# Batched x·yᵀ kernel with hand-written semaphores: in-line identity construction and the PE loop's handshakes

A Trainium2 kernel in Tile, reviewed for correctness before it was run.

## The reference

~~~python
import numpy as np
def setup_inputs():
    batch, n_heads, seq_t, seq_s, channels = 8, 12, 512, 512, 64
    return {
        "x": np.random.randn(batch, n_heads, seq_t, channels).astype(np.float32),
        "y": np.random.randn(batch, n_heads, seq_s, channels).astype(np.float32),
    }
def reference(x: np.ndarray, y: np.ndarray) -> np.ndarray:
    return np.einsum('bhtc,bhsc->bhts', x, y).astype(np.float32)
import numpy as _np_drawn
_drawn = setup_inputs
def setup_inputs():
    _np_drawn.random.seed(105514959)
    return _drawn()
~~~

## The kernel before

This version failed with a data race:

~~~text
RaceCondition: Single-core race (core 0)
READ(ident_61) without proper synchronization with prior op WRITE(ident_61) which is Pool instruction #5, but this READ is only synchronized with Pool instructions through #4.
Prior Instruction I-251 :  PL Memset out=[dt.bfloat16@ident_61_set:[[128, 128], [1, 128]]] mode=Const constant=0 
Current Instruction I-252 :  PL TensorScalarAffineSelect out=[dt.bfloat16@ident_61_set:[[128, 128], [1, 128]]] in=[R[Pool_val_1065353216_253], dt.bfloat16@ident_61_set:[[128, 128], [1, 128]]] base=0 pattern=[[-1, 128]] channel_multiplier=1 compare_op=AluOpType.not_equal fill_value=nan 
~~~

~~~python
from contextlib import ExitStack
import concourse.bass as bass
import concourse.tile as tile
from concourse import bass_utils, mybir
from concourse._compat import with_exitstack
from concourse.masks import make_identity
@with_exitstack
def kernel_body(
    ctx: ExitStack,
    tc: tile.TileContext,
    x: bass.AP,
    y: bass.AP,
    out: bass.AP,
):
    nc = tc.nc
    B, H, T, C = x.shape
    _, _, S, _ = y.shape
    P = 128
    G = 4
    Q = P // G
    R = T // Q
    NG = B * H // G
    K = R // 2
    BODY = 6
    NL = 6
    NO = 4
    NT = 2
    fp32 = mybir.dt.float32
    bf16 = mybir.dt.bfloat16
    COPY = mybir.ActivationFunctionType.Copy
    assert C * 2 == P and S == T and R == 16 and NG % BODY == 0
    xv = x.rearrange("b h t c -> (b h t c)").rearrange("(g p n) -> g p n", p=P, n=R * C)
    yv = y.rearrange("b h t c -> (b h t c)").rearrange("(g p n) -> g p n", p=P, n=R * C)
    ov = out.rearrange("b h t s -> (b h t s)").rearrange("(g p n) -> g p n", p=P, n=R * S)
    sb = ctx.enter_context(tc.tile_pool(name="sb", bufs=1))
    ps = ctx.enter_context(tc.tile_pool(name="ps", bufs=1, space=bass.MemoryType.PSUM))
    ident = sb.tile([P, P], bf16)
    xs = sb.tile([P, NL, R * C], fp32)
    ys = sb.tile([P, NL, R * C], fp32)
    xb = sb.tile([P, NT, R * C], bf16)
    yb = sb.tile([P, NT, R, 2, C], bf16)
    xT = sb.tile([P, NT, K, P], bf16)
    yT = sb.tile([P, NT, G * Q, R], bf16)
    ot = sb.tile([P, NO, R, S], fp32)
    pt = ps.tile([P, 2, K, P], bf16)
    pm = ps.tile([P, 3, 2, S], fp32)
    sem = {}
    def S_(name):
        if name not in sem:
            sem[name] = tc.alloc_semaphore(name)
        return sem[name]
    def store_cuts(g):
        n = 4 if g in (0, NG - 1) else 1
        return [(i * R // n, (i + 1) * R // n) for i in range(n)]
    landed = [0] * NG
    for g in range(NG):
        landed[g] = 16 * sum(len(store_cuts(i)) for i in range(g % NO, g + 1, NO))
    with tc.tile_critical():
        for name in ("ident", "yb", "xb", "T", "y0", "y1", "x", "ma", "mv", "oa", "ov"):
            S_(name)
        for i in range(NL):
            S_(f"ldx{i}"), S_(f"ldy{i}")
        for i in range(NO):
            S_(f"st{i}")
        for i in range(2):
            S_(f"pt{i}")
        for i in range(3):
            S_(f"pm{i}")
        def load(g):
            i = g % NL
            if g >= NL:
                nc.sync.wait_ge(S_("y1"), g - NL + 1)
                nc.sync.wait_ge(S_("x"), g - NL + 1)
            nc.sync.dma_start(ys[:, i], yv[g]).then_inc(S_(f"ldy{i}"), 16)
            nc.sync.dma_start(xs[:, i], xv[g]).then_inc(S_(f"ldx{i}"), 16)
        for g in range(NL):
            load(g)
        done = 0
        for g in range(NG):
            o = ot[:, g % NO].rearrange("p r s -> p (r s)")
            for a, b in store_cuts(g):
                done += 1
                nc.sync.wait_ge(S_("oa"), done)
                nc.sync.wait_ge(S_("ov"), done)
                nc.sync.dma_start(ov[g][:, a * S:b * S], o[:, a * S:b * S]).then_inc(S_(f"st{g % NO}"), 16)
            if g + NL < NG:
                load(g + NL)
        for g in range(NG - NO, NG):
            nc.sync.wait_ge(S_(f"st{g % NO}"), landed[g])
        make_identity(nc, ident)
        nc.gpsimd.drain().then_inc(S_("ident"), 1)
        for g in range(NG):
            i, t = g % NL, g % NT
            nc.gpsimd.wait_ge(S_(f"ldy{i}"), 16 * (g // NL + 1))
            if g >= NT:
                nc.gpsimd.wait_ge(S_("y1"), g - NT + 1)
            nc.gpsimd.tensor_copy(
                yb[:, t], ys[:, i].rearrange("p (r c) -> p r c", c=C).unsqueeze(2).to_broadcast([P, R, 2, C])
            ).then_inc(S_("yb"), 1)
            nc.gpsimd.wait_ge(S_(f"ldx{i}"), 16 * (g // NL + 1))
            if g >= NT:
                nc.gpsimd.wait_ge(S_("x"), g - NT + 1)
            nc.gpsimd.tensor_copy(xb[:, t], xs[:, i]).then_inc(S_("xb"), 1)
        nc.gpsimd.sem_inc(S_("yb"), 1)
        nc.gpsimd.sem_inc(S_("xb"), 1)
        pe = nc.tensor
        def take(name, n=1):
            pe.wait_ge(S_(name), n)
            pe.sem_inc(S_(name), -n)
        def transposes(src, bank, signal):
            take(f"pt{bank}")
            for k in range(K):
                ins = pe.transpose(pt[:, bank, k], src(k), ident)
            ins.then_inc(S_(signal), 1)
        def prepare(i):
            t = i % NT
            take("yb")
            for half in range(2):
                transposes(
                    lambda k: yb[:, t, half * K + k].rearrange("p a c -> p (a c)"),
                    (3 * i + half) % 2, f"y{half}",
                )
                yield
            take("xb")
            transposes(lambda k: xb[:, t, k * P:(k + 1) * P], (3 * i + 2) % 2, "x")
            yield
        pe.wait_ge(S_("ident"), 1)
        for i in range(2):
            pe.sem_inc(S_(f"pt{i}"), 1)
        for i in range(3):
            pe.sem_inc(S_(f"pm{i}"), 1)
        for _ in prepare(0):
            pass
        with pe.Fori(0, NG // BODY):
            for i in range(BODY):
                t = i % NT
                steps = prepare(i + 1)
                take("T", 3)
                for k in range(K):
                    if k in (1, 3, 5):
                        next(steps)
                    m = (i * K + k) % 3
                    take(f"pm{m}")
                    for h in range(G):
                        for par in range(2):
                            ins = pe.matmul(
                                pm[h * Q:(h + 1) * Q, m, par, :],
                                xT[par * C:(par + 1) * C, t, k, h * Q:(h + 1) * Q],
                                yT[par * C:(par + 1) * C, t, h * Q:(h + 1) * Q].rearrange("c n k -> c (n k)"),
                                start=True, stop=True,
                            )
                    ins.then_inc(S_("ma" if k % 2 == 0 else "mv"), 1)
        def copy(eng, dst, src):
            if eng is nc.scalar:
                return eng.activation(dst, src, COPY)
            return eng.tensor_copy(dst, src)
        def evacuate(eng, g, j):
            t, bank = g % NT, (3 * g + j) % 2
            eng.wait_ge(S_(("y0", "y1", "x")[j]), g + 1)
            if j < 2:
                dst, src = yT[:, t, :, j * K:(j + 1) * K], pt[:, bank].rearrange("p k n -> p n k")
            else:
                dst, src = xT[:, t], pt[:, bank]
            copy(eng, dst, src).then_inc(S_(f"pt{bank}"), 1)
        for eng, mine, first, ready, stored in (
            (nc.vector, (0, 2), 1, "mv", "ov"),
            (nc.scalar, (1,), 0, "ma", "oa"),
        ):
            def prep(g, js):
                if g < NG:
                    for j in js:
                        evacuate(eng, g, j)
                        eng.drain().then_inc(S_("T"), 1)
            prep(0, mine)
            for g in range(NG):
                o = g % NO
                if g >= NO:
                    eng.wait_ge(S_(f"st{o}"), landed[g - NO])
                after = {2 * (j + (first == 0)): j for j in mine}
                cuts = [b for _, b in store_cuts(g)]
                for k in range(first, K, 2):
                    m = (g * K + k) % 3
                    eng.wait_ge(S_(ready), g * (K // 2) + k // 2 + 1)
                    copy(eng, ot[:, o, 2 * k:2 * k + 2], pm[:, m]).then_inc(S_(f"pm{m}"), 1)
                    if 2 * k + 2 in cuts or 2 * k + 4 in cuts:
                        eng.drain().then_inc(S_(stored), 1)
                    if k // 2 < 3 and k // 2 in mine:
                        prep(g + 1, (k // 2,))
_INS = ['x', 'y']
_OUTS = [((8, 12, 512, 512), 'float32')]
def kernel(**inputs):
    import numpy as _np
    import concourse.bacc as _bacc
    import concourse.tile as _tile
    from concourse import mybir as _mybir
    from concourse.bass_utils import run_bass_kernel_spmd as _run
    nc = _bacc.Bacc("TRN2", target_bir_lowering=False, num_devices=1)
    arrays, args = {}, []
    for name in _INS:
        a = _np.ascontiguousarray(inputs[name])
        if a.dtype.kind in "iu":
            a = a.astype(_np.int64)
        arrays[f"in_{name}_dram"] = a
        args.append(nc.dram_tensor(f"in_{name}_dram", a.shape, _mybir.dt.from_np(a.dtype), kind="ExternalInput").ap())
    for i, (shape, dtype) in enumerate(_OUTS):
        dt = _mybir.dt.from_np(_np.dtype(dtype))
        args.append(nc.dram_tensor(f"out_{i}_dram", shape, dt, kind="ExternalOutput").ap())
    with _tile.TileContext(nc) as tc:
        kernel_body(tc, *args)
    r = _run(nc, [arrays], core_ids=[0])
    got = tuple(r.results[0][f"out_{i}_dram"] for i in range(len(_OUTS)))
    return got[0]
~~~

## The change

The kernel computes `bhtc,bhsc->bhts` for 96 heads in 24 groups of four. Pool casts the inputs to bf16, PE transposes them and multiplies, and Vector and Scalar evacuate PSUM while SP streams loads and stores. The change replaces `make_identity` with an explicit memset and `affine_select`, with a semaphore wait between them. PE now waits for `ident` to reach 2, so that it starts transposing only after the finished identity is in SBUF.

~~~diff
--- before.py
+++ after.py
@@ -2,9 +2,8 @@
 import concourse.bass as bass
 import concourse.tile as tile
 from concourse import bass_utils, mybir
 from concourse._compat import with_exitstack
-from concourse.masks import make_identity
 @with_exitstack
 def kernel_body(
     ctx: ExitStack,
     tc: tile.TileContext,
@@ -86,10 +85,14 @@
             if g + NL < NG:
                 load(g + NL)
         for g in range(NG - NO, NG):
             nc.sync.wait_ge(S_(f"st{g % NO}"), landed[g])
-        make_identity(nc, ident)
-        nc.gpsimd.drain().then_inc(S_("ident"), 1)
+        nc.gpsimd.memset(ident, 0.0).then_inc(S_("ident"), 1)
+        nc.gpsimd.wait_ge(S_("ident"), 1)
+        nc.gpsimd.affine_select(
+            out=ident, in_=ident, compare_op=mybir.AluOpType.not_equal, fill=1.0, base=0,
+            pattern=[[-1, P]], channel_multiplier=1,
+        ).then_inc(S_("ident"), 1)
         for g in range(NG):
             i, t = g % NL, g % NT
             nc.gpsimd.wait_ge(S_(f"ldy{i}"), 16 * (g // NL + 1))
             if g >= NT:
@@ -123,9 +126,9 @@
                 yield
             take("xb")
             transposes(lambda k: xb[:, t, k * P:(k + 1) * P], (3 * i + 2) % 2, "x")
             yield
-        pe.wait_ge(S_("ident"), 1)
+        pe.wait_ge(S_("ident"), 2)
         for i in range(2):
             pe.sem_inc(S_(f"pt{i}"), 1)
         for i in range(3):
             pe.sem_inc(S_(f"pm{i}"), 1)
~~~

## The check

The check is the build for the chip, then a run in the instruction-level simulator with its race detector on. The run must end, and the outputs must be finite and agree with the reference within bounds. The ways it can end:

A. it passes
B. a data race: two accesses to the same memory (SBUF, PSUM or DRAM) that nothing orders, a PSUM bank conflict among them
C. a semaphore race: a wait that different increments can meet, or an increment or clear that is not ordered with a wait and can change what the wait sees
D. deadlock or hang: instructions wait on each other for ever, whether the build finds the cycle, the simulator stops, or the run times out
E. NaN or inf turns up in an output or on the way
F. wrong values: finite, but they differ from the reference by more than the check allows
G. a read of memory that was never written or still holds another tile's data, or an access out of bounds
H. the build refuses the kernel: no space, an operand or instruction that the hardware rules do not allow, or a check of the builder such as low-precision accumulation
I. the chip stops the program with an error

## The review, before the run

**Identity.** The memset increments `ident` to 1, Pool waits for 1, `affine_select` raises it to 2, and `pe.wait_ge(S_("ident"), 2)` follows. Both increments are needed and they are ordered. The reported race is closed.

**Space.** SBUF use is about 200.25 KiB per partition. PSUM is 2 banks for `pt` plus 6 for `pm`, all 8. Neither changes, and the old version already reached the simulator.

**Loads.** `load(g)` waits for `y1` and `x` to reach `g-NL+1`. Both follow PE reads that followed Pool's casts, so `xs`/`ys` slots and the `ld*` semaphores are reused safely.

**`yb`, `xb`.** Pool waits for `y1`/`x` at `g-NT+1` before it overwrites a slot. Safe.

**`xT`, `yT`.** The evacuation of group g+1 waits for a transpose signal that PE issues after all matmuls of g-1. Vector and Scalar write disjoint `k` columns of `yT`. Safe if overlap is judged by exact bytes.

**`pm`.** Use n takes bank n%3 and its evacuating engine returns it, so at most one token is out. The two `par` row tiles write different banks.

**`ot`, stores.** Groups 0 and 23 give four `oa` and four `ov` increments, the others one each, matching `store_cuts`. `landed` gives 16 per store, and `st3` ends at 16·9 = 144. Safe.

**Layout and numerics.** Row t = (p%32)·16 + 2k + par and column s = n·16 + r both match the output view. bf16 operands with a 64-term fp32 sum should be accurate enough.

**`T`.** Each group gives two increments from Vector and one from Scalar. PE takes 3, and no increment for the next group can arrive before that take.

**`pt` tokens, the least trusted place.** Transpose batch n = 3g + j uses bank n%2. PE takes one token per batch, and `evacuate` returns one.

PE runs `prepare(0)` and then `prepare(i + 1)` in each of 24 bodies, so groups 0 to 24. That is 75 batches: 38 takes of `pt0` and 37 of `pt1`.

Evacuations happen only under `if g < NG`, so for groups 0 to 23. That is 72 in all, 36 per bank. With one initial token each, `pt0` and `pt1` each receive 37. `pt0` is one short.

On the last trip with i = 5, `prepare(6)` stands for group 24:
- At k=1 it passes `take("yb")` through Pool's extra `sem_inc`. It takes the `pt0` token left by Scalar's evacuation of (23, j=1).
- At k=3 it takes the `pt1` token left by Vector's evacuation of (23, j=2).
- At k=5 the extra `xb` increment lets it through, and `transposes(...)` asks for `pt0` again. Only `evacuate(eng, 24, 0)` could return it, and `prep(24, …)` does nothing.

PE then stops before the matmuls k=5, 6, 7 of group 23. Vector waits on `mv` for k=5, Scalar on `ma` for k=6, and SP on `ov` for the third cut. Nothing can release them. The phantom group's `yb` and `xb` were balanced, but its third `pt` take was not.

**What might be reported earlier.** The final `nc.gpsimd.sem_inc(S_("yb"), 1)` and its `xb` twin are plain increments after copies that signal on completion. The Trainium skill's PSUM page says a sequencer-only increment can fire while engine work is in flight. The `xb` one follows the last copy with no wait or drain. A strict checker could say PE's late `xb` wait can be met by either increment. The negative `sem_inc` in `take` runs concurrently with Pool's next increments, another possible complaint. Both arithmetics are sound in the usual order of completion.

A 3%, B 8%, C 20%, D 62%, E 1%, F 2%, G 1%, H 2%, I 1%.

Forecast: D

## The result

The version failed with a semaphore race.

~~~text
SemaphoreRace: Pool (I-396) increments semaphore 101:yb from 1 to 2 and is not ordered after PE (I-804)'s wait for it >= 1, which can be met by Pool (I-386) (incremented it to 1) and also by this update: on hardware the wait may pass after either.
~~~

## The repair

A later version passed the same check. Against the failing version:

~~~diff
--- before.py
+++ after.py
@@ -55,7 +55,7 @@
     for g in range(NG):
         landed[g] = 16 * sum(len(store_cuts(i)) for i in range(g % NO, g + 1, NO))
     with tc.tile_critical():
-        for name in ("ident", "yb", "xb", "T", "y0", "y1", "x", "ma", "mv", "oa", "ov"):
+        for name in ("ident", "yb0", "yb1", "xb0", "xb1", "T", "y0", "y1", "x", "ma", "mv", "oa", "ov"):
             S_(name)
         for i in range(NL):
             S_(f"ldx{i}"), S_(f"ldy{i}")
@@ -99,13 +99,15 @@
                 nc.gpsimd.wait_ge(S_("y1"), g - NT + 1)
             nc.gpsimd.tensor_copy(
                 yb[:, t], ys[:, i].rearrange("p (r c) -> p r c", c=C).unsqueeze(2).to_broadcast([P, R, 2, C])
-            ).then_inc(S_("yb"), 1)
+            ).then_inc(S_(f"yb{t}"), 1)
             nc.gpsimd.wait_ge(S_(f"ldx{i}"), 16 * (g // NL + 1))
             if g >= NT:
                 nc.gpsimd.wait_ge(S_("x"), g - NT + 1)
-            nc.gpsimd.tensor_copy(xb[:, t], xs[:, i]).then_inc(S_("xb"), 1)
-        nc.gpsimd.sem_inc(S_("yb"), 1)
-        nc.gpsimd.sem_inc(S_("xb"), 1)
+            nc.gpsimd.tensor_copy(xb[:, t], xs[:, i]).then_inc(S_(f"xb{t}"), 1)
+        nc.gpsimd.wait_ge(S_("y1"), NG - NT + 1)
+        nc.gpsimd.sem_inc(S_(f"yb{NG % NT}"), 1)
+        nc.gpsimd.wait_ge(S_("x"), NG - NT + 1)
+        nc.gpsimd.sem_inc(S_(f"xb{NG % NT}"), 1)
         pe = nc.tensor
         def take(name, n=1):
             pe.wait_ge(S_(name), n)
@@ -117,14 +119,14 @@
             ins.then_inc(S_(signal), 1)
         def prepare(i):
             t = i % NT
-            take("yb")
+            take(f"yb{t}")
             for half in range(2):
                 transposes(
                     lambda k: yb[:, t, half * K + k].rearrange("p a c -> p (a c)"),
                     (3 * i + half) % 2, f"y{half}",
                 )
                 yield
-            take("xb")
+            take(f"xb{t}")
             transposes(lambda k: xb[:, t, k * P:(k + 1) * P], (3 * i + 2) % 2, "x")
             yield
         pe.wait_ge(S_("ident"), 2)
@@ -174,6 +176,9 @@
                     for j in js:
                         evacuate(eng, g, j)
                         eng.drain().then_inc(S_("T"), 1)
+                elif 0 in js:
+                    eng.wait_ge(S_("y0"), g + 1)
+                    eng.sem_inc(S_(f"pt{3 * g % 2}"), 1)
             prep(0, mine)
             for g in range(NG):
                 o = g % NO
~~~

## Which parts matter

Each of these was run through the same check:

- the repair without its part at lines 58 to 58 (from `for name in ("ident", "yb", "xb", "T", "y0", "y1", "x", "ma", "mv", "o`) of the failing version: passed the check
- only the part of the repair at lines 102 to 102 (from `).then_inc(S_("yb"), 1)`) of the failing version: deadlocked ("DeadlockException: Deadlock detected! / simulate(): machine quiescent with 8 timeline(s) still parked — deadlock: /   core 0 I-1142: parked on SemWait { wait: SyncWait { sync_type: semaphore, id: 104, ant_name: Some("y0"), wait_mode: sem_ge_imm, wait_value: Some(1), wait_reg: None }, receive_overhead_ns: 7 }")
- only the part of the repair at lines 106 to 108 (from `nc.gpsimd.tensor_copy(xb[:, t], xs[:, i]).then_inc(S_("xb"), 1)`) of the failing version: deadlocked ("DeadlockException: Deadlock detected! / simulate(): machine quiescent with 8 timeline(s) still parked — deadlock: /   core 0 I-1147: parked on SemWait { wait: SyncWait { sync_type: semaphore, id: 106, ant_name: Some("x"), wait_mode: sem_ge_imm, wait_value: Some(1), wait_reg: None }, receive_overhead_ns: 7 }")
- only the part of the repair at lines 120 to 120 (from `take("yb")`) of the failing version: deadlocked ("DeadlockException: Deadlock detected! / simulate(): machine quiescent with 8 timeline(s) still parked — deadlock: /   core 0 I-1142: parked on SemWait { wait: SyncWait { sync_type: semaphore, id: 104, ant_name: Some("y0"), wait_mode: sem_ge_imm, wait_value: Some(1), wait_reg: None }, receive_overhead_ns: 7 }")
- only the part of the repair at lines 127 to 127 (from `take("xb")`) of the failing version: deadlocked ("DeadlockException: Deadlock detected! / simulate(): machine quiescent with 8 timeline(s) still parked — deadlock: /   core 0 I-1145: parked on SemWait { wait: SyncWait { sync_type: semaphore, id: 106, ant_name: Some("x"), wait_mode: sem_ge_imm, wait_value: Some(1), wait_reg: None }, receive_overhead_ns: 7 }")
- the repair without its part at lines 102 to 102 (from `).then_inc(S_("yb"), 1)`) of the failing version: deadlocked ("DeadlockException: Deadlock detected! / simulate(): machine quiescent with 8 timeline(s) still parked — deadlock: /   core 0 I-1144: parked on SemWait { wait: SyncWait { sync_type: semaphore, id: 106, ant_name: Some("y0"), wait_mode: sem_ge_imm, wait_value: Some(1), wait_reg: None }, receive_overhead_ns: 7 }")

## Why

The fault is the pairing of one semaphore, `yb`, used as a stock of tokens, with the closing line `nc.gpsimd.sem_inc(S_("yb"), 1)`. PE's `take("yb")` waits for >= 1 and subtracts 1, so it cannot tell which increment it received.

**Which instructions.** Assume one number per emitted instruction, in code order. Successive `yb` copies on Pool are then 4, 5 or 6 numbers apart. A gap of 10 fits only the copy for g=22 and the closing increment:
- From copy 22 to copy 23 is 6 numbers.
- From copy 23 the `ldx` wait, the `x` wait, the `xb` copy and the `sem_inc` add 4.

So I-386 is the copy for group 22 and I-396 is the closing increment.

On PE, setup and `prepare(0)` take I-398 to I-437, and each unrolled body has 116 instructions. I-804 is then the `yb` wait of body i=3, with six numbers left for loop setup. That body prepares groups 4, 10, 16 and 22. The two counts agree on group 22.

**Order of events.** The last wait before the closing increments is group 23's `nc.gpsimd.wait_ge(S_("x"), g - NT + 1)`, that is x >= 22. It proves only that group 21 has been transposed. PE's wait for group 22 comes later in its code. The closing increment is a sequencer operation and need not wait for the copies still running. The message has it raise `yb` from 1 to 2; whether that 1 was the untaken token of I-386 or came from group 23's copy is not shown. No wait orders it after the landing of I-386 or after I-804's wait, so either increment could satisfy I-804. By the same reasoning it could stand in for group 23's token.

**The repair.**
- `yb{t}`/`xb{t}` give each parity its own semaphore. The copy for g+2 already waits for y1 >= g+1, which follows PE's wait for g, so a semaphore's next increment is ordered after its previous wait.
- `nc.gpsimd.wait_ge(S_("y1"), NG - NT + 1)` holds the closing `yb0` increment until y1 >= 23, after PE's wait for group 22. The `x` wait does the same for `xb0`.

Read from the code, both are needed. Parity alone leaves the closing `yb0` increment unordered against group 22's wait. The waits alone leave group 23's copy and the closing increment on one `yb`. Neither half was run alone. Together they add real ordering, so they cure the race.

**The `elif 0 in js` lines** mend a separate fault. `pt0` gets 1 + 36 = 37 tokens but 38 takes. In code order, PE in the last body takes `pt0` at k=1 for group 24, `pt1` at k=3, and `pt0` again at k=5. On Vector, `prep(24, (0,))` comes after its k=1 copy and returned nothing. So PE would wait at k=5 for a token that Vector never gives, and Vector would wait on `mv` for k=5. The race stopped the run first. No run isolates this part.

**Other parts.** Line 58 does not decide the outcome: `S_` allocates on first use, and the repair passed without it. The five deadlocked runs split a semaphore name between Pool and PE. They stop at `y0` or `x` >= 1, in group 0, so they show only that the names must match. The identity lines have nothing to do with this failure.

**Not settled.** The copy for g+1 is also not ordered after PE's wait for g. The report names no such pair, though by the instruction count copies up to group 22 had incremented `yb` before it; why is not shown.

## On a chip

It could do harm: the closing token can let PE pass the wait for group 22 or 23 before that group's cast has landed, and the transposes would then read an older group from `yb`, giving wrong numbers. This rests on the code and on the Trainium skill's PSUM page, which says that a sequencer-only increment is no completion signal for engine work still in flight. How often it would happen is not run; the separate shortage on `pt0` would hang the chip by the code's arithmetic, also not run.

## The review in hindsight

The review came close to the cause and chose another letter. It named "The final `nc.gpsimd.sem_inc(S_("yb"), 1)` and its `xb` twin" as increments that can fire early, then set them aside with "Both arithmetics are sound in the usual order of completion." Correct totals do not say which increment meets which wait.

Two things were left out. "Pool waits for `y1`/`x` at `g-NT+1` before it overwrites a slot. Safe." is right for the slot and says nothing of the token. The same wait shows that Pool's next increment needs only group g-2 transposed, so it is not ordered after PE's wait for group g-1.

Under "What might be reported earlier" the review raised the timing of its two suspects and did not work it out. The closing increments become free at x >= 22, while PE still has to prepare groups 22 and 23. The `pt0` shortage bites only at k=5 of the last body, so the race had to come first. The review named PE's late `xb` wait, an exposure that the repair also closes; the wait in the message is the `yb` wait for group 22.

The `pt0` count of 38 takes against 37 tokens holds by the code, and the repair adds exactly the missing return.

## What to carry to other kernels

When a semaphore is used as a stock of tokens, check for each increment that it is ordered after the consumer's previous wait on that semaphore, or otherwise cannot meet that wait in another increment's place; balanced totals are not enough. Look hardest at plain increments that pay for a phantom last trip: they are no completion signal for copies before them that no wait or drain covers, and every other token the phantom trip takes must also be supplied. When two faults are found, place them in time before saying which one shows first.
